# A change to a kernel

A Trainium2 kernel in raw Bass. Each change is traced through the code before it is run; then its result is given, and at the end why.

## The inputs

From the reference program:

~~~python
D_MODEL = 2048
BATCH = 1
SEQ = 256
DEPTH = 2
N_META = 16
N_A = DEPTH // 2
N_B = DEPTH - N_A
HG_KDIM = 128
HG_HEADS = D_MODEL // HG_KDIM
HG_FDIM = HG_HEADS * HG_KDIM
HG_VDIM = D_MODEL // HG_HEADS
CHUNK = 64
FOX_HEADS = 16
FOX_HDIM = D_MODEL // FOX_HEADS
Q_BLOCK = 128
EPS = 1e-6
MASK_VALUE = -1e30
DEPTH_2 = 1
HYENA_WIDTH = 1024
HYENA_ORDER = 2
HYENA_EMB = 33
HYENA_FILTER_HIDDEN = 64
HYENA_FAST_DECAY = 0.3
HYENA_SLOW_DECAY = 1.5
HYENA_TARGET = 1e-2
MLSTM_WIDTH = 1024
MLSTM_HEADS = 4
MLSTM_HEAD_DIM = MLSTM_WIDTH // MLSTM_HEADS
MLSTM_CHUNK = 128
N_MLSTM_GATES = 4 * MLSTM_HEADS
SHORT_CONV = 3
SHORT_CONV_CH = 3 * HYENA_WIDTH + 2 * MLSTM_WIDTH
IN_COLS = SHORT_CONV_CH + 2 * MLSTM_WIDTH + N_MLSTM_GATES + 2 * D_MODEL
FFN_HIDDEN = -(-8 * D_MODEL // (3 * 256)) * 256
RMS_EPS = 1e-6
_drawn_inputs = setup_inputs
def setup_inputs(seed=0):
    out = dict(first_inputs(seed))
    for name, value in second_inputs(seed + 1).items():
        if name != "x":
            out[name + "_2"] = value
    return out
def setup_inputs(seed=0):
    import zlib
    import numpy as np
    out = dict(_drawn_inputs(seed))
    spreads = {}
    factors = {'gamma_lb': 6.844,
     'a_norm': 3.129,
     'a_out_norm': 4.174,
     'kv_norm': 8.0,
     'fox_b_f': 4.451,
     'fox_k_norm': 8.0,
     'b_norm': 8.0,
     'b_q_norm': 8.0,
     'filt_freq1_2': 30.072,
     'filt_freq2_2': 30.968,
     'norm1_w_2': 8.0,
     'w_in_2': 3.483,
     'conv_w_2': 3.466,
     'conv_b_2': 64.0,
     'filt_w1_2': 3.624,
     'filt_b1_2': 4.386,
     'filt_w2_2': 3.616,
     'filt_b2_2': 8.0,
     'filt_w3_2': 3.584,
     'hyena_bias_2': 5.976,
     'mlstm_gate_bias_2': 64.0,
     'w_branch_a_2': 3.52,
     'w_branch_b_2': 64.0,
     'w_out_2': 3.473,
     'norm2_w_2': 64.0,
     'w_gate_up_2': 33.992,
     'w_down_2': 34.008}
    for name, (base, spread) in spreads.items():
        noise = np.random.default_rng([zlib.crc32(name.encode()), seed]).standard_normal(out[name].shape)
        drawn = base * np.exp(spread * noise) if base else spread * noise
        out[name] = jnp.asarray(drawn.astype(out[name].dtype))
    for name, factor in factors.items():
        out[name] = (out[name] * factor).astype(out[name].dtype)
    return out
~~~

## The kernel

This version passes the check below. Parts that the changes do not touch are left out, as marked.

~~~python
from contextlib import ExitStack
import numpy as np
import concourse.bass as bass
from concourse import mybir
F32 = mybir.dt.float32
F32R = mybir.dt.float32r
U32 = mybir.dt.uint32
ALU = mybir.AluOpType
ACT = mybir.ActivationFunctionType
X = mybir.AxisListType.X
P = 128
D = 2048
NT = D // P
META, SEQ = 16, 256
T = META + SEQ
HEADS = 16
HW = 1024
HT = HW // P
MH = 4
FFN = 5632
FT = FFN // P
FILT = 64
# ... lines 23 to 83 left out
def program(nc, stream, h_in, params, consts, masks_a, mask_fox, mask_ml, dft, windows, z_pos, w1, w2, w3, out,
# ... lines 85 to 95 left out
    with ExitStack() as ctx:
        sems = {}
        def S(name):
            if name not in sems:
                sems[name] = ctx.enter_context(nc.semaphore(name))
            return sems[name]
        def sb(stack, name, shape, dt=F32):
            return stack.enter_context(nc.sbuf_tensor(name, shape, dt))
# ... lines 104 to 111 left out
        h2T = sb(ctx, "h2T", [FILT, SEQ])
        ident = cst[:, 0:128]
        ones = cst[:, 128:256]
        PS = ctx.enter_context(nc.psum_tensor("PS", [P, 8, 512], F32))
        def pc(name, i, rows=slice(0, P)):
            return par[rows, COLS[name] + i:COLS[name] + i + 1]
# ... lines 118 to 128 left out
        with ExitStack() as ph:
            m_VT = sb(ph, "m_VT", [P, 2, HW])
# ... lines 131 to 133 left out
            MR = sb(ph, "MR", [MH, 2, 6, SEQ])
        with ExitStack() as ph:
            y_win = sb(ph, "y_win", [P, 2, 2, 512])
            y_FB = sb(ph, "y_FB", [P, 2, 2, 512])
            y_SUM = sb(ph, "y_SUM", [P, 2, 512])
            y_K = sb(ph, "y_K", [P, 2, 2, 512])
            y_U = sb(ph, "y_U", [P, 2, 512])
# ... lines 141 to 145 left out
        with ExitStack() as ph:
# ... lines 147 to 156 left out
            f_w = sb(ph, "f_w", [FILT, 2, FILT])
            f_t = sb(ph, "f_t", [FILT, 4, SEQ])
        with ExitStack() as ph:
# ... lines 160 to 170 left out
            with ExitStack() as sub:
                BN = sb(sub, "BN", [P, NT, T])
            with ExitStack() as sub:
                b_SQ = [sb(sub, f"b_SQ{s}", [P, T + SEQ]) for s in range(2)]
                b_rms = sb(sub, "b_rms", [HEADS, 2, T + SEQ])
                b_VT = [sb(sub, f"b_VT{s}", [P, 384]) for s in range(2)]
                b_L = [sb(sub, f"b_L{s}", [P, 416]) for s in range(2)]
        with ExitStack() as ph:
            MG = sb(ph, "MG", [P, 2 * NT, SEQ])
            HY = sb(ph, "HY", [P, 3 * HT, SEQ])
            MO = sb(ph, "MO", [P, HT, SEQ])
            with ExitStack() as sub:
                MV = sb(sub, "MV", [P, HT, SEQ])
                QK = sb(sub, "QK", [P, 2 * HT, SEQ])
                ml_m = sb(sub, "ml_m", [P, 2, 2, SEQ])
# ... lines 186 to 193 stand in the diff
            GH = sb(ph, "GH", [P, FT, SEQ], F32R)
            GL = sb(ph, "GL", [P, FT, SEQ], F32R)
            g_s = sb(ph, "g_s", [P, GROUP, SEQ])
            g_p = sb(ph, "g_p", [P, GROUP, SEQ])
        block = ctx.enter_context(nc.Block())
        for name in ("a_in", "kv", "b_in", "w2", "gate_up"):
            prod[name].x_ready = piece0[name]
        prod["b_in"].full_rms = True
# ... lines 202 to 210 left out
        def follow(eng, q, chunk, before, parts, mid=lambda: None):
# ... lines 212 to 250 left out
        def _(gp):
            gp.dma_start(zp[:, :], z_pos).then_inc(S("mlp_landed"), 16)
            gp.dma_start(f_w[0:EMB, 0, :], w1).then_inc(S("mlp_landed"), 16)
            gp.dma_start(f_w[:, 1, :], w2).then_inc(S("mlp_landed"), 16)
            gp.dma_start(a_m[:, :, :], masks_a).then_inc(S("masks_a_landed"), 16)
            for h in range(HEADS):
                gp.wait_ge(S("a_exp"), 4 * (h + 1))
                w = W4[h % 4]
                gp.tensor_tensor(w[:, 2, :], AF[:, h, :], w[:, 2, :], ALU.mult).then_inc(S("a_state_in"), 1)
                gp.tensor_tensor(w[:, 3, :], AQ[:, h, :], w[:, 3, :], ALU.mult).then_inc(S("a_state_in"), 1)
            if stop == "a":
                return
            gp.wait_ge(S("xl_ready"), x_split["kv"])
            gp.dma_start(fox_m[:, :], mask_fox).then_inc(S("mask_fox_landed"), 16)
            if stop == "b":
                return
# ... lines 267 to 279 stand in the diff
            def own(ins, name=None, count=None):
                if name is None:
                    n_self[0] += 1
                name, count = name or "act_own", count or n_self[0]
                ins.then_inc(S(name), 1)
                act.wait_ge(S(name), count)
            def chunk(q, p, gg, c):
                s = q.slot(gg, c)
                act.wait_ge(landed[s], q.landings(p, gg, c) * 16)
                act.wait_ge(chunk_used, q.index(p, gg, c) + 1)
                act.activation(hi[s][:, :], raw[s][:, :], ACT.Copy).then_inc(hi_ready, 1)
            def mini(m):
                for c in range(2):
# ... lines 293 to 295 left out
                    act.activation(hi[k % RING][:, :], raw[k % RING][:, :], ACT.Copy).then_inc(hi_ready, 1)
# ... lines 297 to 307 left out
            def scaled_input(name, i, scratch, tok0, n):
                act.wait_ge(chunk_used, prod[name].c0 + RING)
                for q in range(4):
                    act.wait_ge(S("xg_ready"), 16 * i[0] + 4 * q + 4)
                    act.activation(XH[:, 4 * q:4 * q + 4, 0:n], scratch[:, 4 * q:4 * q + 4, 0:n], ACT.Copy)\
# ... lines 313 to 321 left out
            def filter_sine(layer):
                act.wait_ge(S("f_arg"), layer + 1)
                act.activation(h2T[:, :] if layer else f_t[:, 3, :], f_t[:, 0, :], ACT.Sin)\
# ... lines 325 to 348 left out
            def a_exps(h):
                w = W4[h % 4]
                act.wait_ge(S("a_diff"), 4 * (h + 1))
                own(act.activation(w[:, 1, :], w[:, 0, :], ACT.Exp, scale=-1.0), "a_exp", 4 * h + 1)
# ... lines 353 to 355 left out
            def a_mix():
# ... lines 357 to 360 left out
                for i in range(HEADS + 2):
                    if i + 1 < HEADS:
                        a_exps(i + 1)
                    if i < HEADS:
# ... lines 365 to 368 left out
                        act.activation(a_VT[s][:, 0:256], PS[:, s, 128:384], ACT.Copy).then_inc(S("a_v"), 1)
                        act.activation(a_VT[s][0:16, 256:384], PS[0:16, s, 0:128], ACT.Copy).then_inc(S("a_v"), 1)
                    if i >= 2:
# ... lines 372 to 376 left out
                        act.activation(AQ[:, h, :], PS[:, 7, 0:T], ACT.Copy).then_inc(S("a_oe"), 1)
# ... lines 378 to 393 left out
            def b_mix():
# ... lines 395 to 408 left out
                for i in range(HEADS + 2):
                    if i < HEADS:
# ... lines 411 to 414 left out
                        act.activation(b_VT[s][:, 0:256], PS[:, 4, 128:384], ACT.Copy).then_inc(S("b_v"), 1)
                        act.activation(b_VT[s][0:16, 256:384], PS[0:16, 4, 0:128], ACT.Copy).then_inc(S("b_v"), 1)
# ... lines 417 to 421 left out
                    if 1 <= i <= HEADS:
# ... lines 423 to 426 left out
                        act.activation(b_PT[h % 2][:, 0:256], PS[:, 6, 0:256], ACT.Copy).then_inc(S("b_pta"), 1)
                    if i >= 2:
                        h = i - 2
                        act.wait_ge(S("b_y"), h + 1)
                        act.activation(XH[:, h, 0:SEQ], b_Y[h % 3][:, :], ACT.Copy).then_inc(S("xh_ready"), 1)
# ... lines 432 to 443 left out
            def mixers():
                tail_w2()
                act.wait_ge(S("m_gates_scaled"), 1)
                for d in range(2):
                    for k in range(2):
                        r = 32 * (2 * d + k)
                        act.activation(MR[:, d, k, :], small[r:r + MH, 0, 0:SEQ], ACT.Identity,
                                             bias=pc("gate_b", 0, slice(r, r + MH))).then_inc(S("m_gates"), 1)
                act.wait_ge(S("m_abs"), 1)
                own(act.activation(MR[:, :, 3, :], MR[:, :, 2, :], ACT.Exp, scale=-1.0))
                act.activation(MR[:, :, 3, :], MR[:, :, 3, :], ACT.Ln, bias=ones[0:MH, 0:1]).then_inc(S("m_ln"), 1)
                for b in range(4):
                    act.wait_ge(S("m_vt"), b + 1)
                    act.activation(m_VT[:, b // 2, 512 * (b % 2):512 * (b % 2) + 512], PS[:, 4 + b, :], ACT.Copy)\
# ... lines 458 to 461 left out
                act.activation(m_C[:, :], PS[:, 2, 0:16], ACT.Copy).then_inc(S("m_c"), 1)
                act.wait_ge(S("m_c"), 1)
                for n in range(2 * MH + 1):
                    if n < 2 * MH:
# ... lines 466 to 469 left out
                        for st in range(2):
                            k = 8 * d + 4 * st + h
                            act.activation(m_W[s][:, st, :], m_NM[s][:, st, :], ACT.Exp, bias=m_C[:, k:k + 1])\
                                .then_inc(S("m_w"), 1)
                    if n >= 1:
                        h, d = (n - 1) // 2, (n - 1) % 2
                        act.wait_ge(S("m_num"), n)
# ... lines 477 to 491 stand in the diff
                        act.wait_ge(S("y_out"), 4)
                    else:
                        src = MO[:, 4 * (k - 2):4 * (k - 2) + 4, :]
                    act.activation(XH[:, 4 * k:4 * k + 4, 0:SEQ], src, ACT.Copy).then_inc(S("xh_ready"), 1)
            q = prod["br_a"]
            follow(act, q, chunk, mixers, [(2, nothing)])
            follow(act, prod["br_b"], chunk, lambda: None, [(2, nothing)])
            def split_mixed():
                for k in range(4):
# ... lines 501 to 503 left out
                    act.activation(XH[:, 4 * k:4 * k + 4, 0:SEQ], MG[:, 4 * k:4 * k + 4, :], ACT.Copy)\
# ... lines 505 to 509 left out
            def gate_up(p, gg):
# ... lines 511 to 513 left out
                else:
                    act.wait_ge(S("g_prod"), p + 1)
                    act.activation(GH[:, bass.ds(p * 4, 4), :], g_p[:, :, :], ACT.Copy).then_inc(S("gh_ready"), 1)
# ... lines 517 to 524 left out
        def _(dve):
            n_self = [0]
            def own(ins, name=None, count=None):
                if name is None:
                    n_self[0] += 1
                name, count = name or "dve_own", count or n_self[0]
                ins.then_inc(S(name), 1)
                dve.wait_ge(S(name), count)
            def own_last(ins):
                n_self[0] += 1
                ins.then_inc(S("dve_own"), 1)
            def own_wait():
                dve.wait_ge(S("dve_own"), n_self[0])
            def chunk(q, p, gg, c):
# ... lines 539 to 541 left out
                dve.tensor_tensor(lo[s][:, :], raw[s][:, :], hi[s][:, :].bitcast(F32), ALU.subtract)\
                    .then_inc(lo_ready, 1)
            def mini(m):
                for c in range(2):
# ... lines 546 to 548 left out
                    dve.tensor_tensor(lo[k % RING][:, :], raw[k % RING][:, :], hi[k % RING][:, :].bitcast(F32),
                                      ALU.subtract).then_inc(lo_ready, 1)
# ... lines 551 to 560 left out
            def gained(k, gain, scratch, tok0, n):
                for t in range(4 * k, 4 * k + 4):
                    dve.tensor_scalar(scratch[:, t, 0:n], H[:, t, tok0:tok0 + n], pc(gain, t), None, ALU.mult)\
                        .then_inc(S("xg_ready"), 1)
            def residual(q, gain, scratch, tok0, n):
                def after(p, gg):
                    group_done(dve, q, p, gg)
                    dst = H[:, p * 8 + 4 * gg:p * 8 + 4 * gg + 4, T - q.tokens:T]
                    dve.tensor_tensor(dst, dst, bank_group(gg, q.tokens), ALU.add).then_inc(bank_free[gg], 1)
# ... lines 570 to 581 left out
            def lo_piece(name, k, src, n):
                dve.wait_ge(S("xh_ready"), piece0[name] + k + 1)
                dve.tensor_tensor(XL[:, 4 * k:4 * k + 4, 0:n], src, XH[:, 4 * k:4 * k + 4, 0:n].bitcast(F32),
                                  ALU.subtract).then_inc(S("xl_ready"), 1)
# ... lines 586 to 591 left out
            dve.sem_inc(lo_ready, RING)
# ... lines 593 to 614 left out
            def a_mid():
# ... lines 616 to 619 left out
                dve.tensor_tensor(gam[:, 1, :], g0, gam[:, 0, :], ALU.subtract).then_inc(S("gam_diff"), 1)
                dve.tensor_tensor(gam[:, 2, :], g1, gam[:, 0, :], ALU.subtract).then_inc(S("gam_diff"), 1)
# ... lines 622 to 626 left out
            def forget(quarter):
                hs = range(4 * quarter, 4 * quarter + 4)
                evacuate = scaled(q, AV, 4) if quarter < 2 else scaled(q, AZ, 6)
                def after(p, gg):
                    evacuate(p, gg)
                    if gg == 1:
# ... lines 633 to 635 left out
                        for h in hs:
                            dve.tensor_scalar(AF[:, h, :], AF[:, h, :], gam[:, 6, h:h + 1], gam[:, 5, h:h + 1],
                                              ALU.mult, ALU.add).then_inc(S("a_forget"), 1)
                        dve.wait_ge(S("a_log"), quarter + 1)
                        dve.tensor_scalar(AF[:, 4 * quarter:4 * quarter + 4, :], AF[:, 4 * quarter:4 * quarter + 4, :],
                                          -1.0, 1.0, ALU.mult, ALU.add).then_inc(S("a_keys"), 1)
# ... lines 642 to 647 left out
            def a_diffs(h):
# ... lines 649 to 659 left out
                dve.tensor_tensor(w[:, 2, 0:META], AB[:, h, META - 1:META].to_broadcast([P, META]), AB[:, h, 0:META],
                                  ALU.subtract).then_inc(S("a_diff"), 1)
# ... lines 662 to 666 left out
            def a_mix():
# ... lines 668 to 673 left out
                own_wait()
                a_diffs(0)
                a_intra(0)
                for i in range(HEADS + 1):
# ... lines 678 to 695 left out
                    if i >= 1:
# ... lines 697 to 704 left out
                        for c in range(1, 4):
                            ins = dve.scalar_tensor_tensor(out=ss[:, c, :], in0=ss[:, c - 1, :], scalar=dec[:, h, c:c + 1],
# ... lines 707 to 715 left out
                for g in range(5):
                    if g < 4:
# ... lines 718 to 722 left out
                        own_wait()
                        dst = AQ[:, 4 * g:4 * g + 4, :]
                        dve.tensor_tensor(dst, dst, AZ[:, 4 * g:4 * g + 4, :], ALU.mult).then_inc(S("a_gated"), 1)
                    if g >= 1:
                        k = g - 1
                        dve.wait_ge(S("xh_ready"), piece0["a_out"] + g)
                        dve.tensor_tensor(XL[:, 4 * k:4 * k + 4, :], AQ[:, 4 * k:4 * k + 4, :],
                                          XH[:, 4 * k:4 * k + 4, :].bitcast(F32), ALU.subtract).then_inc(S("xl_ready"), 1)
            tail = follow(dve, prod["a_out"], chunk, a_mix, [(2, residual(prod["a_out"], "kv_norm", AB, 0, T))])
            if stop == "a":
                tail()
                dve.drain()
                dve.sem_inc(S("result_ready"), 4)
# ... lines 736 to 746 left out
            def b_input():
# ... lines 748 to 750 left out
                dve.sem_inc(bank_free[0], 1)
# ... lines 752 to 758 left out
            def b_logits(h):
# ... lines 760 to 765 left out
                for i, (a, b) in enumerate(((0, 144), (144, 416))):
                    dve.scalar_tensor_tensor(out=b_L[s][:, a:b], in0=PS[:, 2 + s, a:b],
                                             scalar=b_FQ[:, HEADS * i + h:HEADS * i + h + 1],
                                             in1=fox_m[:, a:b], op0=ALU.add, op1=ALU.add).then_inc(S("b_logit"), 1)
# ... lines 770 to 786 left out
            def b_mix():
# ... lines 788 to 801 left out
                for i in range(HEADS + 3):
# ... lines 803 to 819 left out
                    if i >= 3:
                        h = i - 3
                        dve.wait_ge(S("xh_ready"), piece0["b_out"] + h + 1)
                        dve.tensor_tensor(XL[:, h, 0:SEQ], b_Y[h % 3][:, :], XH[:, h, 0:SEQ].bitcast(F32),
                                          ALU.subtract).then_inc(S("xl_ready"), 1)
            tail_b = follow(dve, prod["b_out"], chunk, b_mix, [(2, residual(prod["b_out"], "norm1", MG, META, SEQ))])
            if stop == "b":
                tail_b()
                dve.drain()
                dve.sem_inc(S("result_ready"), 4)
                return
            q = prod["w2"]
            def conv(dst_tiles, tile0):
                rest = MG[:, 2 * NT - GROUP:2 * NT, :]
                def after(p, gg):
# ... lines 835 to 841 left out
                    def src(j, a, b):
                        return rest[:, j, a:b]
                    def col(name, j, k=0):
                        return par[:, bass.ds(p * 8 + (4 * gg + j + COLS[name] + 40 * k), 1)]
                    steps = p * 24 + 12 * gg
                    for j in range(GROUP):
                        dve.tensor_scalar(dst(j, 0, SEQ), src(j, 0, SEQ), col("conv_w", j, 1), col("conv_b", j),
                                          ALU.mult, ALU.add).then_inc(S("conv_step"), 1)
                    dve.wait_ge(S("conv_step"), steps + 4)
                    for j in range(GROUP):
                        dve.scalar_tensor_tensor(out=dst(j, 1, SEQ), in0=src(j, 0, SEQ - 1), scalar=col("conv_w", j, 0),
                                                 in1=dst(j, 1, SEQ), op0=ALU.mult, op1=ALU.add)\
                            .then_inc(S("conv_step"), 1)
                    dve.wait_ge(S("conv_step"), steps + 8)
                    for j in range(GROUP):
                        dve.scalar_tensor_tensor(out=dst(j, 0, SEQ - 1), in0=src(j, 1, SEQ), scalar=col("conv_w", j, 2),
                                                 in1=dst(j, 0, SEQ - 1), op0=ALU.mult, op1=ALU.add)\
# ... lines 859 to 864 left out
            tail_w2 = follow(dve, q, chunk, w2_input,
                             [(3, conv(HY, 0)), (2, conv(QK, 3 * HT)), (1, scaled(q, MV, 5)), (1, scaled(q, MO, 6)),
                              (4, scaled(q, MG, 7))], lambda: rms(2, SEQ))
            mini(prod["gates"])
            def mlstm():
                dve.wait_ge(chunk_used, prod["gates"].c0 + 2 + RING)
                own(dve.tensor_tensor(small[:, 0, 0:SEQ], PS[:, 0, 0:SEQ], small[:, 1, 0:SEQ], ALU.mult),
                    "m_gates_scaled", 1)
                dve.sem_inc(bank_free[0], 1)
# ... lines 874 to 877 left out
                own(dve.scalar_tensor_tensor(out=MR[:, :, 1, :], in0=MR[:, :, 1, :], scalar=0.0, in1=MR[:, :, 3, :],
                                             op0=ALU.min, op1=ALU.subtract))
                one = ones[0:MH, 0:1].to_broadcast([MH, SEQ])
                def way(d, k):
                    return MR[:, 0, k, :] if d == 0 else MR[:, 1, k, ::-1]
                for d in range(2):
                    own(dve.tensor_tensor_scan(way(d, 2), one, way(d, 1), 0.0, ALU.mult, ALU.add))
                own(dve.tensor_tensor(MR[:, :, 0, :], MR[:, :, 0, :], MR[:, :, 2, :], ALU.subtract), "m_cr", 1)
                for d in range(2):
                    own(dve.tensor_tensor_scan(way(d, 4), way(d, 0), way(d, 0), 0.0, ALU.max, ALU.max))
                own(dve.tensor_scalar(MR[:, :, 5, :], MR[:, :, 4, :], -1.0, None, ALU.mult), "m_negm", 1)
                own(dve.tensor_tensor(MR[:, :, 3, :], MR[:, :, 5, :], MR[:, :, 2, :], ALU.subtract))
                dve.tensor_scalar(MR[:, :, 3, :], MR[:, :, 3, :], 88.0, None, ALU.min).then_inc(S("m_floor_arg"), 1)
                dve.wait_ge(S("mask_ml_landed"), 16)
                for n in range(2 * MH + 1):
                    if n < 2 * MH:
# ... lines 894 to 897 left out
                        dve.tensor_tensor(m_NM[s][:, :, :], PS[:, 2 + s, 0:SEQ].unsqueeze(1).to_broadcast([P, 2, SEQ]),
                                          ml_m[:, d, :, :], ALU.add).then_inc(S("m_arg"), 1)
                    if n >= 1:
# ... lines 901 to 904 left out
                        if n1 >= 2:
                            dve.wait_ge(S("m_num"), n1 - 1)
# ... lines 907 to 909 left out
                dve.wait_ge(S("m_num"), 2 * MH)
                dve.wait_ge(S("m_floor"), 1)
                own(dve.tensor_copy(MR[:, :, 0, :], PS[0:MH, 6:8, 0:SEQ]))
                own(dve.scalar_tensor_tensor(out=MR[:, :, 0, :], in0=MR[:, :, 0, :], scalar=-1.0, in1=MR[:, :, 0, :],
                                             op0=ALU.mult, op1=ALU.max))
                own(dve.tensor_tensor(MR[:, :, 0, :], MR[:, :, 0, :], MR[:, :, 1, :], ALU.max))
                dve.reciprocal(MR[:, :, 2, :], MR[:, :, 0, :]).then_inc(S("m_rden"), 1)
                dve.wait_ge(S("m_nume"), 2 * MH)
                for h in range(MH):
                    dve.wait_ge(S("m_rspread"), h + 1)
                    fw, bw = QK[:, 2 * h:2 * h + 2, :], QK[:, 8 + 2 * h:8 + 2 * h + 2, :]
                    for d, t in enumerate((fw, bw)):
                        r = PS[:, h, SEQ * d:SEQ * d + SEQ].unsqueeze(1).to_broadcast([P, 2, SEQ])
                        own_last(dve.tensor_tensor(t, t, r, ALU.mult))
                    own_wait()
                    own(dve.tensor_tensor(fw, fw, bw, ALU.add))
                    y = MO[:, 2 * h:2 * h + 2, :]
                    if h == 0:
# ... lines 928 to 976 stand in the diff
                hyena()
                split("branches", lambda k: (HY if k < 2 else MO)[:, 4 * (k % 2):4 * (k % 2) + 4, :], SEQ)
            def branch(q, second):
                def after(p, gg):
                    group_done(dve, q, p, gg)
                    a = MG[:, bass.ds(p * 8 + 4 * gg, 4), :]
                    if second:
# ... lines 984 to 987 left out
                        dve.tensor_tensor(a, a, b, ALU.add).then_inc(S("mixed"), 1)
# ... lines 989 to 998 left out
            if stop == "c":
                tail_o()
                dve.drain()
                dve.sem_inc(S("result_ready"), 4)
# ... lines 1003 to 1008 left out
            def gate_up(p, gg):
# ... lines 1010 to 1012 left out
                else:
# ... lines 1014 to 1018 left out
                    dve.tensor_tensor(GL[:, bass.ds(p * 4, 4), :], g_p[:, :, :],
                                      GH[:, bass.ds(p * 4, 4), :].bitcast(F32), ALU.subtract).then_inc(S("gl_ready"), 1)
# ... lines 1021 to 1030 left out
        def _(pe):
            def passes(bank, n, w_hi, w_lo, x_hi, x_lo, start, stop):
                pe.matmul(PS[:, bank, 0:n], w_hi, x_hi, start=start, stop=False)
                pe.matmul(PS[:, bank, 0:n], w_hi, x_lo, start=False, stop=False)
                return pe.matmul(PS[:, bank, 0:n], w_lo, x_hi, start=False, stop=stop)
            def product(q, xh=XH, xl=XL, mid=None):
                def pair(p, mid):
                    for gg in range(2):
                        pe.wait_ge(bank_free[gg], p + (q.use0[gg] + 1))
                        for c in range(q.k_chunks):
                            s = q.slot(gg, c)
                            pe.wait_ge(lo_ready, q.index(p, gg, c) + (RING + 1))
                            for kk in range(2):
# ... lines 1044 to 1047 left out
                                for j in range(GROUP):
                                    col = slice(512 * kk + 128 * j, 512 * kk + 128 * j + 128)
                                    ins = passes(4 * gg + j, q.tokens, hi[s][:, col], lo[s][:, col],
# ... lines 1051 to 1059 left out
            def mini(m):
                pe.wait_ge(bank_free[0], m.use0[0] + 1)
                for c in range(2):
                    s = (m.c0 + c) % RING
                    pe.wait_ge(lo_ready, m.c0 + c + RING + 1)
                    for kk in range(8):
                        k = 8 * c + kk
                        col = slice(128 * kk, 128 * kk + 128)
# ... lines 1068 to 1082 left out
            pe.sem_inc(chunk_used, RING)
            pe.sem_inc(bank_free[0], 1)
            pe.sem_inc(bank_free[1], 1)
            pe.wait_ge(S("consts_landed"), 16)
            pe.wait_ge(S("mlp_landed"), 48)
            pe.matmul(PS[0:FILT, 6, 0:SEQ], f_w[0:EMB, 0, :], zp[:, :], start=True, stop=True).then_inc(S("f_mm"), 1)
            pe.wait_ge(S("f_sin"), 1)
            pe.matmul(PS[0:FILT, 6, 0:SEQ], f_w[:, 1, :], f_t[:, 3, :], start=True, stop=True).then_inc(S("f_mm"), 1)
# ... lines 1091 to 1207 left out
            def b_turn(h):
# ... lines 1209 to 1217 left out
                pe.transpose(PS[:, 6, 128:256], L[:, 160:288], ident).then_inc(S("b_pt"), 1)
# ... lines 1219 to 1249 left out
            for b in range(4):
                for k in range(4):
                    t = 4 * (b % 2) + k
                    ins = pe.transpose(PS[:, 4 + b, 128 * k:128 * k + 128], MV[:, t, 128 * (b // 2):128 * (b // 2) + 128], ident)
                ins.then_inc(S("m_vt"), 1)
            pe.wait_ge(bank_free[0], prod["br_a"].use0[0] + 1)
            pe.wait_ge(S("m_cr"), 1)
            for d in range(2):
                for st in range(2):
                    k = 8 * d + 4 * st
                    ins = pe.transpose(PS[:, 2, k:k + 4], MR[:, d, 0, 128 * st:128 * st + 128], ident[0:MH, 0:MH])
# ... lines 1261 to 1264 left out
            def m_spread(n):
# ... lines 1266 to 1268 left out
                pe.matmul(PS[:, 2 + n % 2, 0:SEQ], pick(h, MH), MR[:, d, 5, :], start=True, stop=True).then_inc(S("m_spread"), 1)
            def m_scores(h):
                if h >= 2:
                    pe.wait_ge(S("m_p"), 2 * (h - 1))
                for st in range(2):
                    for k in range(2):
                        ins = pe.matmul(PS[:, h % 2, SEQ * st:SEQ * st + SEQ],
                                        QK[:, HT + 2 * h + k, 128 * st:128 * st + 128], QK[:, 2 * h + k, :],
# ... lines 1277 to 1280 left out
            for n in range(2 * MH):
                if n % 2 == 0:
                    m_scores(n // 2)
                if n + 1 < 2 * MH:
# ... lines 1285 to 1288 left out
                for st in range(2):
                    pe.matmul(PS[0:16, 6 + d, 0:SEQ], one_hot(h), w[:, st, :], start=h == 0 and st == 0,
                              stop=h == MH - 1 and st == 1)
                if n >= 2:
                    pe.wait_ge(S("m_nume"), n - 1)
                for k in range(2):
                    for st in range(2):
                        v = 2 * P * h + P * k
                        ins = pe.matmul(PS[:, 4 + d, SEQ * k:SEQ * k + SEQ], m_VT[:, st, v:v + P], w[:, st, :],
                                        start=st == 0, stop=st == 1)
                ins.then_inc(S("m_num"), 1)
            pe.wait_ge(S("m_rden"), 1)
            for h in range(MH):
# ... lines 1302 to 1352 stand in the diff
            product(prod["br_b"])
            pe.wait_ge(S("xl_ready"), x_split["out2"])
            product(prod["out2"])
            if stop == "c":
                return
            product(prod["gate_up"], mid=lambda: squares_sum(3, g_scratch, SEQ))
            pe.wait_ge(S("gl_ready"), 11)
            product(prod["down"], GH, GL)
# ... lines 1361 to 1368 left out
def constants():
# ... lines 1370 to 1386 left out
    for st in range(2):
        src = 128 * st + np.arange(P)[:, None]
        tgt = np.arange(SEQ)[None]
        ml[:, 0, st] = np.where(src <= tgt, 0, MASKED)
        ml[:, 1, st] = np.where(src >= tgt, 0, MASKED)
# ... lines 1392 to 1398 left out
    decay = np.linspace(np.log(1e-2) / 1.5, np.log(1e-2) / 0.3, HW, dtype=f)
    win = np.exp(-pos * np.abs(decay)[None])
    windows = np.stack([win, win])
    windows[1, 0] = 0
    windows = windows.reshape(2, 2, P, HW).transpose(2, 0, 1, 3)
    return {n: np.ascontiguousarray(a, f) for n, a in
            dict(consts=consts, masks_a=masks_a, mask_fox=fox, mask_ml=ml, dft=dft, windows=windows, z_pos=z_pos).items()}
def lay_out(v):
# ... lines 1407 to 1422 left out
    for name, key in (("a_norm", "a_norm"), ("a_out_norm", "a_out_norm"), ("kv_norm", "kv_norm"), ("k_norm", "fox_k_norm"),
                      ("b_norm", "b_norm"), ("q_norm", "b_q_norm"), ("norm1", "norm1_w_2"), ("norm2", "norm2_w_2"),
                      ("norm_f", "norm_f_w_2"), ("hyena_bias", "hyena_bias_2"), ("conv_b", "conv_b_2"),
                      ("conv_w", "conv_w_2")):
        put(name, v[key])
    for i in range(2):
        put(f"gamma{i}", v["gamma_lb"][i])
        par[:FILT, COLS[f"filt_b{i + 1}"]] = v[f"filt_b{i + 1}_2"][0]
# ... lines 1431 to 1447 left out
~~~

## The check

Each version is built for the chip and then run in the instruction-level simulator with its race detector on. The run must end, and the outputs must be finite and agree with the reference within bounds. A version can fail by a data race, a semaphore race, a deadlock, NaN or inf, wrong values, a read of memory that it has not written, or a refusal by the build. The simulator fills memory that was never written with NaN and refuses most reads of bytes that still belong to an earlier tile. The race detector takes semaphore waits and drains, with what follows from them, as order. Queue order serves between TensorE's matmuls and transposes, except in the row-tile case below; on another engine it does not order a compute instruction's write after an earlier compute instruction's read, whatever the distance. It also counts as data races, when nothing orders them, two engines on one PSUM bank and 32-partition quadrant, reads included; two matmuls from different row tiles of one tiling mode into one bank and quadrant; and two Pool instructions in which different Q7 cores both read or both write the same 16 partitions, the cores being counted from each operand's start partition. A wait on an engine's compute instruction covers its earlier compute instructions. Most reads of SBUF or PSUM bytes last written under another tensor's name are refused, padding included.

## Change 1, to the kernel above

~~~diff
--- before.py
+++ after.py
@@ -186,8 +186,10 @@
                 dftm = sb(sub, "dftm", [P, 4, 2, SEQ])
                 m_C = sb(sub, "m_C", [P, 16])
             with ExitStack() as sub:
+                w3_0 = sb(sub, "w3_0", [FILT, 4, 512])
                 y_T = [sb(sub, f"y_T{s}", [P, 2, 512]) for s in range(2)]
-                w3_t = sb(sub, "w3_t", [FILT, 4096])
+                w3_1 = sb(sub, "w3_1", [FILT, 4, 512])
+            w3_t = (w3_0, w3_1)
         with ExitStack() as ph:
             with ExitStack() as sub:
                 g_scratch = sb(sub, "g_scratch", [P, NT, SEQ])
@@ -267,13 +269,15 @@
             gp.wait_ge(S("xl_ready"), x_split["w2"])
             gp.dma_start(ml_m[:, :, :, :], mask_ml).then_inc(S("mask_ml_landed"), 16)
             gp.dma_start(dftm[:, :, :, :], dft).then_inc(S("dft_landed"), 16)
+            w3_halves = w3.rearrange("p (b h n) -> h p b n", h=2, n=512)
+            gp.wait_ge(S("m_vt"), 4)
+            gp.dma_start(w3_0[:, :, :], w3_halves[0]).then_inc(S("w3_landed0"), 16)
+            gp.wait_ge(S("m_num"), 2 * MH)
+            gp.dma_start(y_win[:, :, :, :], windows[:, :, :, 0:512]).then_inc(S("window_landed0"), 16)
             gp.wait_ge(S("m_out"), MH)
-            gp.dma_start(w3_t[:, :], w3).then_inc(S("w3_landed"), 16)
-            for half in range(2):
-                if half:
-                    gp.wait_ge(S("y_windowed"), 4 * 2)
-                gp.dma_start(y_win[:, :, :, :], windows[:, :, :, 512 * half:512 * half + 512])\
-                    .then_inc(S(f"window_landed{half}"), 16)
+            gp.dma_start(w3_1[:, :, :], w3_halves[1]).then_inc(S("w3_landed1"), 16)
+            gp.wait_ge(S("y_windowed"), 4 * 2)
+            gp.dma_start(y_win[:, :, :, :], windows[:, :, :, 512:1024]).then_inc(S("window_landed1"), 16)
         @block.scalar
         def _(act):
             n_self = [0]
@@ -477,15 +481,21 @@
                         act.activation(QK[:, 8 * d + 2 * h:8 * d + 2 * h + 2, :],
                                        PS[:, 4 + d, :].rearrange("p (a t) -> p a t", a=2), ACT.Copy)\
                             .then_inc(S("m_nume"), 1)
-                for u in range(4):
-                    act.wait_ge(S("y_spec"), 2 * u + 1)
-                    if u:
-                        act.wait_ge(S("y_prod"), u)
-                    act.activation(y_K[:, 0, :, :], PS[:, 4:6, :], ACT.Copy).then_inc(S("y_k"), 1)
-                    act.wait_ge(S("y_spec"), 2 * u + 2)
-                    act.activation(y_K[:, 1, :, :], PS[:, 6:8, :], ACT.Copy).then_inc(S("y_k"), 1)
+                def turned(u):
                     act.wait_ge(S("y_ut"), u + 1)
-                    act.activation(y_U[:, :, :], PS[:, 0:2, :], ACT.Copy).then_inc(S("y_u"), 1)
+                    act.activation(y_U[:, :, :], PS[:, 2:4, :], ACT.Copy).then_inc(S("y_u"), 1)
+                def spectrum(u):
+                    for part in range(2):
+                        act.wait_ge(S("y_spec"), 2 * u + part + 1)
+                        if u and part == 0:
+                            act.wait_ge(S("y_prod"), u)
+                        act.activation(y_K[:, part, :, :], PS[:, 4 + 2 * part:6 + 2 * part, :], ACT.Copy)\
+                            .then_inc(S("y_k"), 1)
+                turned(0)
+                spectrum(0)
+                for u in range(1, 4):
+                    spectrum(u)
+                    turned(u)
                 for k in range(4):
                     if k < 2:
                         src = HY[:, 4 * k:4 * k + 4, :]
@@ -928,49 +938,56 @@
                         dve.wait_ge(S("m_o"), 2)
                     dve.tensor_tensor(y, y, fw, ALU.mult).then_inc(S("m_out"), 1)
             def hyena():
-                for half in range(2):
-                    for o in range(2):
-                        u = 2 * half + o
-                        if o == 0:
-                            dve.wait_ge(S(f"window_landed{half}"), 16)
-                        for b in range(4):
-                            dve.wait_ge(S("y_filt"), 4 * u + b + 1)
-                            if u and b == 0:
-                                dve.wait_ge(S("y_spec"), 2 * u)
-                            dve.tensor_tensor(y_FB[:, b // 2, b % 2, :], PS[:, b, :], y_win[:, b // 2, b % 2, :],
-                                              ALU.mult).then_inc(S("y_windowed"), 1)
-                        dve.wait_ge(S("y_windowed"), 4 * (u + 1))
-                        own(dve.tensor_tensor(y_SUM[:, :, :], y_FB[:, 0, :, :], y_FB[:, 1, :, :], ALU.add),
-                            "y_sums", 2 * u + 1)
-                        dve.tensor_tensor(y_FB[:, 0, :, :], y_FB[:, 0, :, :], y_FB[:, 1, :, :], ALU.subtract)\
-                            .then_inc(S("y_sums"), 1)
-                        dve.wait_ge(S("y_uspec"), u + 1)
-                        dve.wait_ge(S("y_k"), 2 * u + 2)
-                        if u:
-                            dve.wait_ge(S("y_inv"), u)
-                        uc, us = PS[:, 2:4, :], PS[:, 4:6, :]
-                        own_last(dve.tensor_tensor(y_T[0][:, :, :], uc, y_K[:, 0, :, :], ALU.mult))
-                        own_last(dve.tensor_tensor(y_T[1][:, :, :], us, y_K[:, 1, :, :], ALU.mult))
-                        own_wait()
-                        own(dve.tensor_tensor(y_T[0][:, :, :], y_T[0][:, :, :], y_T[1][:, :, :], ALU.subtract),
-                            "y_spectrum", 2 * u + 1)
-                        own_last(dve.tensor_tensor(y_T[1][:, :, :], uc, y_K[:, 1, :, :], ALU.mult))
-                        own_last(dve.tensor_tensor(y_K[:, 0, :, :], us, y_K[:, 0, :, :], ALU.mult))
-                        own_wait()
-                        own(dve.tensor_tensor(y_T[1][:, :, :], y_T[1][:, :, :], y_K[:, 0, :, :], ALU.add),
-                            "y_spectrum", 2 * u + 2)
-                        dve.sem_inc(S("y_prod"), 1)
-                        dve.wait_ge(S("y_inv"), u + 1)
-                        for j in range(4):
-                            t = 4 * half + j
-                            own_last(dve.scalar_tensor_tensor(out=HY[:, t, :], in0=HY[:, t, :],
-                                                              scalar=pc("hyena_bias", HT * o + t),
-                                                              in1=PS[:, 6 + j // 2, SEQ * (j % 2):SEQ * (j % 2) + SEQ],
-                                                              op0=ALU.mult, op1=ALU.add))
-                        own_wait()
-                        y = HY[:, 4 * half:4 * half + 4, :]
-                        own(dve.tensor_tensor(y, y, HY[:, HT * (o + 1) + 4 * half:HT * (o + 1) + 4 * half + 4, :],
-                                              ALU.mult), "y_out", u + 1)
+                def windowed(u):
+                    if u % 2 == 0:
+                        dve.wait_ge(S(f"window_landed{u // 2}"), 16)
+                    for b in range(4):
+                        dve.wait_ge(S("y_filt"), 4 * u + b + 1)
+                        if u and b == 0:
+                            dve.wait_ge(S("y_spec"), 2 * u)
+                        dve.tensor_tensor(y_FB[:, b // 2, b % 2, :], PS[:, 4 + b, :], y_win[:, b // 2, b % 2, :],
+                                          ALU.mult).then_inc(S("y_windowed"), 1)
+                    dve.wait_ge(S("y_windowed"), 4 * (u + 1))
+                    own(dve.tensor_tensor(y_SUM[:, :, :], y_FB[:, 0, :, :], y_FB[:, 1, :, :], ALU.add),
+                        "y_sums", 2 * u + 1)
+                    dve.tensor_tensor(y_FB[:, 0, :, :], y_FB[:, 0, :, :], y_FB[:, 1, :, :], ALU.subtract)\
+                        .then_inc(S("y_sums"), 1)
+                def spectra_product(u):
+                    dve.wait_ge(S("y_uspec"), u + 1)
+                    dve.wait_ge(S("y_k"), 2 * u + 2)
+                    if u:
+                        dve.wait_ge(S("y_inv"), u)
+                    uc, us = PS[:, 2:4, :], PS[:, 0:2, :]
+                    own_last(dve.tensor_tensor(y_T[0][:, :, :], uc, y_K[:, 0, :, :], ALU.mult))
+                    own_last(dve.tensor_tensor(y_T[1][:, :, :], us, y_K[:, 1, :, :], ALU.mult))
+                    own_wait()
+                    own(dve.tensor_tensor(y_T[0][:, :, :], y_T[0][:, :, :], y_T[1][:, :, :], ALU.subtract),
+                        "y_spectrum", 2 * u + 1)
+                    own_last(dve.tensor_tensor(y_T[1][:, :, :], uc, y_K[:, 1, :, :], ALU.mult))
+                    own_last(dve.tensor_tensor(y_K[:, 0, :, :], us, y_K[:, 0, :, :], ALU.mult))
+                    own_wait()
+                    own(dve.tensor_tensor(y_T[1][:, :, :], y_T[1][:, :, :], y_K[:, 0, :, :], ALU.add),
+                        "y_spectrum", 2 * u + 2)
+                    dve.sem_inc(S("y_prod"), 1)
+                def gated(u):
+                    half, o = u // 2, u % 2
+                    dve.wait_ge(S("y_inv"), u + 1)
+                    for j in range(4):
+                        t = 4 * half + j
+                        own_last(dve.scalar_tensor_tensor(out=HY[:, t, :], in0=HY[:, t, :],
+                                                          scalar=pc("hyena_bias", HT * o + t),
+                                                          in1=PS[:, j // 2, SEQ * (j % 2):SEQ * (j % 2) + SEQ],
+                                                          op0=ALU.mult, op1=ALU.add))
+                    own_wait()
+                    y = HY[:, 4 * half:4 * half + 4, :]
+                    own(dve.tensor_tensor(y, y, HY[:, HT * (o + 1) + 4 * half:HT * (o + 1) + 4 * half + 4, :],
+                                          ALU.mult), "y_out", u + 1)
+                windowed(0)
+                for u in range(4):
+                    if u < 3:
+                        windowed(u + 1)
+                    spectra_product(u)
+                    gated(u)
             def mixers():
                 tail_w2()
                 mlstm()
@@ -1302,51 +1319,69 @@
                 for d in range(2):
                     ins = pe.matmul(PS[:, h, SEQ * d:SEQ * d + SEQ], pick(h, MH), MR[:, d, 2, :], start=True, stop=True)
                 ins.then_inc(S("m_rspread"), 1)
+            cos_f, sin_f, cos_i, sin_i = range(4)
+            pe.wait_ge(S("dft_landed"), 16)
+            def y_spectrum(bank, m, src):
+                for f in range(2):
+                    for k in range(2):
+                        ins = pe.matmul(PS[:, bank + f, :], dftm[:, m, k, 128 * f:128 * f + 128], src[:, k, :],
+                                        start=k == 0, stop=k == 1)
+                return ins
+            def y_filters(u):
+                if u % 2 == 0:
+                    pe.wait_ge(S(f"w3_landed{u // 2}"), 16)
+                if u:
+                    pe.wait_ge(S("y_k"), 2 * u)
+                for b in range(4):
+                    pe.matmul(PS[:, 4 + b, :], h2T[:, 128 * (b % 2):128 * (b % 2) + 128],
+                              w3_t[u // 2][:, 2 * (u % 2) + b // 2, :], start=True, stop=True)\
+                        .then_inc(S("y_filt"), 1)
+            def y_filter_spectra(u):
+                pe.wait_ge(S("y_sums"), 2 * u + 1)
+                y_spectrum(4, cos_f, y_SUM).then_inc(S("y_spec"), 1)
+                pe.wait_ge(S("y_sums"), 2 * u + 2)
+                y_spectrum(6, sin_f, y_FB[:, 0]).then_inc(S("y_spec"), 1)
+            def y_turn(u):
+                if u:
+                    pe.wait_ge(S("y_prod"), u)
+                if u % 2:
+                    pe.wait_ge(S("y_out"), u)
+                for k in range(2):
+                    for j in range(4):
+                        ins = pe.transpose(PS[:, 2 + k, 128 * j:128 * j + 128],
+                                           HY[:, 4 * (u // 2) + j, 128 * k:128 * k + 128], ident)
+                ins.then_inc(S("y_ut"), 1)
+            def y_input_spectrum(u):
+                pe.wait_ge(S("y_u"), u + 1)
+                if u:
+                    pe.wait_ge(S("y_out"), u)
+                y_spectrum(2, cos_f, y_U)
+                y_spectrum(0, sin_f, y_U).then_inc(S("y_uspec"), 1)
+            def y_back(u):
+                pe.wait_ge(S("y_spectrum"), 2 * u + 2)
+                for j in range(4):
+                    n = 0
+                    for part, m in enumerate((cos_i, sin_i)):
+                        for f in range(2):
+                            ins = pe.matmul(PS[:, j // 2, SEQ * (j % 2):SEQ * (j % 2) + SEQ],
+                                            y_T[part][:, f, 128 * j:128 * j + 128], dftm[:, m, f, :],
+                                            start=n == 0, stop=n == 3)
+                            n += 1
+                ins.then_inc(S("y_inv"), 1)
+            y_filters(0)
             pe.wait_ge(S("m_out"), MH)
-            cos_f, sin_f, cos_i, sin_i = range(4)
-            pe.wait_ge(S("w3_landed"), 16)
-            pe.wait_ge(S("dft_landed"), 16)
-            for half in range(2):
-                for o in range(2):
-                    u = 2 * half + o
-                    if u:
-                        pe.wait_ge(S("y_prod"), u)
-                        pe.wait_ge(S("y_out"), u)
-                    for b in range(4):
-                        col = HW * (2 * o + b // 2) + 512 * half
-                        pe.matmul(PS[:, b, :], h2T[:, 128 * (b % 2):128 * (b % 2) + 128], w3_t[:, col:col + 512],
-                                  start=True, stop=True).then_inc(S("y_filt"), 1)
-                    for part, (m, src) in enumerate(((cos_f, y_SUM), (sin_f, y_FB[:, 0]))):
-                        pe.wait_ge(S("y_sums"), 2 * u + part + 1)
-                        for f in range(2):
-                            for k in range(2):
-                                ins = pe.matmul(PS[:, 4 + 2 * part + f, :], dftm[:, m, k, 128 * f:128 * f + 128],
-                                                src[:, k, :], start=k == 0, stop=k == 1)
-                        ins.then_inc(S("y_spec"), 1)
-                    pe.wait_ge(S("y_sums"), 2 * u + 2)
-                    for k in range(2):
-                        for j in range(4):
-                            ins = pe.transpose(PS[:, k, 128 * j:128 * j + 128], HY[:, 4 * half + j, 128 * k:128 * k + 128],
-                                               ident)
-                    ins.then_inc(S("y_ut"), 1)
-                    pe.wait_ge(S("y_u"), u + 1)
-                    pe.wait_ge(S("y_k"), 2 * u + 2)
-                    for part, m in enumerate((cos_f, sin_f)):
-                        for f in range(2):
-                            for k in range(2):
-                                ins = pe.matmul(PS[:, 2 + 2 * part + f, :], dftm[:, m, k, 128 * f:128 * f + 128],
-                                                y_U[:, k, :], start=k == 0, stop=k == 1)
-                    ins.then_inc(S("y_uspec"), 1)
-                    pe.wait_ge(S("y_spectrum"), 2 * u + 2)
-                    for j in range(4):
-                        n = 0
-                        for part, m in enumerate((cos_i, sin_i)):
-                            for f in range(2):
-                                ins = pe.matmul(PS[:, 6 + j // 2, SEQ * (j % 2):SEQ * (j % 2) + SEQ],
-                                                y_T[part][:, f, 128 * j:128 * j + 128], dftm[:, m, f, :],
-                                                start=n == 0, stop=n == 3)
-                                n += 1
-                    ins.then_inc(S("y_inv"), 1)
+            y_turn(0)
+            y_filter_spectra(0)
+            y_filters(1)
+            for u in range(4):
+                y_input_spectrum(u)
+                if u < 3:
+                    y_filter_spectra(u + 1)
+                y_back(u)
+                if u < 2:
+                    y_filters(u + 2)
+                if u < 3:
+                    y_turn(u + 1)
             pe.wait_ge(S("y_out"), 4)
             pe.wait_ge(S("xl_ready"), x_split["branches"])
             product(prod["br_a"])
~~~

### Trace

1. The hunks, in order.
   - Allocation: `w3_t` [64, 4096] becomes `w3_0` and `w3_1`, each [64, 4, 512], with `y_T` between them.
   - Pool queue: the w3 load is split in two, gated on `m_vt` and `m_out`. The first window load is now gated on `m_num`.
   - ACT: `turned` reads banks 2-3 (formerly 0-1), and `spectrum` still reads banks 4-7, in a new order.
   - DVE: `hyena` is split into `windowed`, `spectra_product` and `gated`. Filters are read from banks 4-7, us from banks 0-1, and inverses from banks 0-1.
   - PE: the loop is split into functions and pipelined, and `y_filters(0)` is issued before `pe.wait_ge(S("m_out"), MH)`.

2. Placement. The earlier sub-stack holds MV at bytes 0-8191, QK at 8192-24575, then ml_m, dftm and m_C. The new one puts `w3_0` at 0-8191, y_T[0] and y_T[1] at 8192-16383 (QK tiles 0-7), and `w3_1` at 16384-24575 (QK tiles 8-15). The total stays at 24 KiB, and dftm is not covered.

3. Does the early `w3_0` load overwrite MV while it is still read? MV is read by the four transpose groups that end in `ins.then_inc(S("m_vt"), 1)`. The Trainium skill states that matmuls complete in program order, so m_vt = 4 covers all sixteen transposes. The load is ordered.

4. Does `w3_1` overwrite QK too early? It waits for m_out = 4. Each m_out follows `own(dve.tensor_tensor(fw, fw, bw, ALU.add))`, the last use of bw for that head, so the load comes after it. y_T overlays fw, whose last read is the DVE multiply that carries m_out. The first y_T write follows `dve.wait_ge(S("y_uspec"), 1)`; PE reaches that increment after waiting for m_out = 4. The read is therefore ordered through PE.

5. Does the early window load hit m_VT? Both phase stacks open with an 8192-byte tensor, m_VT and y_win. Readers of m_VT are the numerator matmuls, each n ending in an m_num increment, and the load waits for 8. That covers all of them.

6. w3 layout. The old column was `HW * (2 * o + b // 2) + 512 * half`. The rearrangement `(b h n)` with h=2, n=512 gives column 1024*b + 512*h + n. The new index `w3_t[u // 2][:, 2 * (u % 2) + b // 2, :]` names b = 2*o + b//2 and h = half. For u=3, b=3 both give 3072 + 512 = 3584. The values match.

7. `y_filters(0)` writes banks 4, 5, 6 and 7. Which earlier users of those banks are finished by then? On PE the waits before it are `m_rden` >= 1, `dft_landed` >= 16 and `w3_landed0` >= 16. The branch `if u:` skips the y_k wait at u=0.

8. Banks 6-7: the denominators are read by `dve.tensor_copy(MR[:, :, 0, :], PS[0:MH, 6:8, 0:SEQ])`, which precedes the reciprocal that increments m_rden. That wait covers them.

9. Banks 4-5: numerators go to `PS[:, 4 + d, ...]`, and ACT copies them to QK with m_nume. PE's numerator loop waits `m_nume` >= n-1 for n >= 2, so the last trip, n=7, waits for 6. Copies 7 (h=3, d=0, bank 4) and 8 (h=3, d=1, bank 5) are not covered by PE's own waits.

10. Does m_rden cover copies 7 and 8 through DVE? DVE runs `wait_ge(m_num, 8)`, `wait_ge(m_floor, 1)`, the copy and the max operations, then the reciprocal with m_rden. Only afterwards does it run `dve.wait_ge(S("m_nume"), 2 * MH)`. m_num is PE's own count, so it carries nothing about the ACT copies.

11. Could m_floor carry it? Its increment is in a left-out line. In the ACT mixers, the left-out lines before the n loop, and those inside `if n < 2 * MH`, all come before the copy of trip n=8. After `act.wait_ge(S("m_num"), n)` the printed text is the copy alone, then `turned(0)`. No ACT instruction between copy 8 and the new code can post m_floor. A DVE wait for m_nume = 8 inside its own loop, ahead of the last DVE product, is also impossible, since copy 8 needs m_num = 8, which needs that product.

12. Could the landing semaphores carry it? The Pool queue issues `w3_0` after m_vt = 4, and the dft load after `xl_ready`. Both precede the numerators. The four m_rspread groups between write banks 0-3 and, as the lines print, have no wait of their own.

13. The pair is therefore open: ACT reads `PS[:, 5, :]` (copy 8), PE writes `PS[:, 5, :]` in `y_filters(0)` at b=1, with no semaphore path from the first to the second. Bank 4 is in the same position with copy 7. In the old code bank 4 was first rewritten after m_out, and DVE posts m_out only after m_nume = 8; moving the filters above that wait dropped the edge. The Trainium skill states that a TensorE write and a ScalarE read on one bank and quadrant collide without arbitration. The check takes waits as order, so the time DVE spends on the reciprocal gives no cover.

14. The pipeline afterwards. `y_filters(1)` waits for y_k = 2, so ACT has emptied banks 4-7. `windowed(1)` waits y_spec = 2 before rewriting y_FB. `spectrum(1)` waits for y_prod = 1, which follows `spectra_product(0)`, and DVE reaches that after `windowed(1)`, needing only y_filt = 8.

15. Deadlock at middle and last trips: `y_filters(2)` needs y_k = 4, given by `spectrum(1)`. `y_turn(1)` needs y_out = 1 from `gated(0)`, which needs y_inv = 1 from `y_back(0)`, issued earlier. `window_landed1` needs y_windowed = 8, met by `windowed(1)`. At u=3 PE runs the input spectrum and `y_back(3)`, and `gated(3)` gives y_out = 4. No cycle appears.

16. Banks 0-3: `y_turn(0)` follows m_out = 4, so DVE's reads of the spread reciprocals are over. `y_input_spectrum(u)` waits y_u = u+1 before rewriting bank 2, and y_out = u before bank 0. `y_back` waits for y_spectrum = 2u+2, after DVE has read us. These hold.

17. Weighing: layout, overlays, pipeline order and indices close. The missing edge between ACT's last numerator copies and PE's first filter matmuls in banks 4-5 stands on every schedule as a matter of order, and it comes before any later stage. The forecast is a data race reported on PSUM bank 4 or 5.

Verdict before the run: it fails with a data race (chance of passing: 6 in 100).

### Result

The version failed with a data race.

~~~text
PsumBankConflict: PSUM bank conflict (core 0): PE WRITE(PS) and the earlier Activation READ(PS) both use PSUM bank 4, partitions 0-31, and nothing orders them: the earlier instruction is Activation instruction #873 and engine PE is only synchronized with Activation instructions through #872.
Prior Instruction I-2331 : ACT Activation wait:S[m_num]>=7 out=[dt.float32@QK_set+1536:[[4096, 128], [1, 512]]] in=[dt.float32@PS_set+2048:[[4096, 128], [1, 512]], 0, 1, 0] func=ActivationFunctionType.Copy  update:S[m_nume]++1
Current Instruction I-12770 :  PE Matmult wait:S[w3_landed0]>=16 out=[dt.float32@PS_set+2048:[[4096, 128], [1, 512]]] in=[dt.float32@w3_0_set:[[2048, 64], [1, 512]], dt.float32@h2T_set:[[256, 64], [1, 128]]] start_tensor_calc=True stop_tensor_calc=True tile_size=(64, 128) tile_position=(0, 0)  update:S[y_filt]++1
~~~

## Trying a fix

Step 13 found it: Activation instruction #873 with `m_num` >= 7 is copy 7, the bank 4 reader, against the `y_filters(0)` matmul. Bank 5 has the same gap. A PE wait for both copies closes it and leaves the filters ahead of `m_out`.

~~~diff
--- before.py
+++ after.py
@@ -1369,4 +1369,5 @@
                             n += 1
                 ins.then_inc(S("y_inv"), 1)
+            pe.wait_ge(S("m_nume"), 2 * MH)
             y_filters(0)
             pe.wait_ge(S("m_out"), MH)
~~~

Eight `m_nume` increments end ACT's copies out of banks 4 and 5, and ACT can post all eight once PE has posted `m_num` = 8, so the new wait cannot form a cycle. Banks 6 and 7 are already covered by `m_rden`. The remaining risk is a later conflict in the pipeline, or wrong values, that this early stop hid; the handovers of banks 0-7, `y_FB`, `y_K` and `y_T` recount cleanly. Chance of passing: 88 in 100.

The patched version passed the check.

The pass confirms that the `m_nume` >= 8 wait closes the conflict under the checker; the patched version was not run on a chip. It cures the fault by ordering both copies before the first filter matmul. It gives up only overlap of `y_filters(0)` with those copies, and the filters still precede the `m_out` wait.

## Why change 1 failed

The deciding rule comes from the check: two engines on one PSUM bank and quadrant need an order, reads included. Before the change, PE's `m_out` wait supplied it for banks 4 and 5, since DVE posts `m_out` only after `m_nume` = 8.

The Trainium skill says the chip neither arbitrates nor stalls there, so an overlap raises an error, and a colliding read mostly returns wrong data. Whether these accesses would overlap on a chip is unclear.

The trace in hindsight. Steps 9 to 13 decided it. The message names the bank 4 pair, which step 13 gave second; the bank 5 pair was not reported.

Step 14's "needing only y_filt = 8" is false: `windowed(1)` also waits for `y_spec` >= 2, which that step itself cites. Step 12's "Both precede the numerators" is unproven: `m_vt` = 4 does not order the `w3_0` load before them. The sound reason is that neither load waits on the copies. Step 10's "carries nothing about the ACT copies" is too strong: `m_num` = 8 carries the six copies that PE awaited, but not 7 and 8.

Step 11 reasoned around a left-out `m_floor` line; the message bears out its conclusion.

To carry over. When a PE block is moved above a wait or given new PSUM banks, list the last access, read or write, of every other engine to each bank and quadrant. Check that a remaining wait, direct or through another engine, covers it, the final loop trips included: a wait such as `m_nume` >= n-1 leaves the last two copies uncovered.
